# A change to a kernel

A Trainium2 kernel in Tile for eight cores. Each change is traced through the code before it is run; then its result is given, and at the end why.

## The inputs

From the reference program:

~~~python
D_MODEL = 1024
BATCH = 1
SEQ = 1024
DEPTH = 1
MIX_WIDTH = D_MODEL
POOL_WIDTH = MIX_WIDTH // 2
POOL_WINDOWS = (2, 4, 8, 16)
N_POOL_GROUPS = len(POOL_WINDOWS)
POOL_GROUP = POOL_WIDTH // N_POOL_GROUPS
NA_WIDTH = MIX_WIDTH - POOL_WIDTH
NA_HEAD_DIM = 64
NA_HEADS = NA_WIDTH // NA_HEAD_DIM
GRID_W = 64
WIN_ROWS = 8
WIN_COLS = 16
COL_BLOCK = 16
COL_BAND = 2 * WIN_COLS
N_COL_BLOCKS = GRID_W // COL_BLOCK
D_FF = 4 * D_MODEL
IN_WIDTH = POOL_WIDTH + 3 * NA_WIDTH
EPS = 1e-6
kernel_name = "hybrid_pool_neighbourhood_attn_block"
_drawn_inputs = setup_float32
def setup_float32(seed: int = 0) -> dict:
    key = jax.random.key(0)
    ks = jax.random.split(key, 12)
    f32 = jnp.float32
    x = jax.random.normal(ks[0], (BATCH, SEQ, D_MODEL), f32)
    norm_mix_g = 1.0 + 0.02 * jax.random.normal(ks[1], (DEPTH, D_MODEL), f32)
    w_in = jax.random.normal(ks[2], (DEPTH, D_MODEL, IN_WIDTH), f32) * D_MODEL ** -0.5
    w_pool = jax.random.normal(ks[3], (DEPTH, N_POOL_GROUPS, POOL_GROUP, POOL_GROUP), f32) * POOL_GROUP ** -0.5
    pool_scale = 1.0 + 0.1 * jax.random.normal(ks[4], (DEPTH, POOL_WIDTH), f32)
    rpb = 0.5 * jax.random.normal(ks[5], (DEPTH, NA_HEADS, 2 * WIN_ROWS - 1, 2 * WIN_COLS - 1), f32)
    w_out = jax.random.normal(ks[6], (DEPTH, MIX_WIDTH, D_MODEL), f32) * MIX_WIDTH ** -0.5
    norm_mlp_g = 1.0 + 0.02 * jax.random.normal(ks[7], (DEPTH, D_MODEL), f32)
    w_up = jax.random.normal(ks[8], (DEPTH, D_MODEL, D_FF), f32) * D_MODEL ** -0.5
    w_down = jax.random.normal(ks[9], (DEPTH, D_FF, D_MODEL), f32) * D_FF ** -0.5
    final_g = 1.0 + 0.02 * jax.random.normal(ks[10], (D_MODEL,), f32)
    return {"x": x, "norm_mix_g": norm_mix_g, "w_in": w_in, "w_pool": w_pool,
            "pool_scale": pool_scale, "rpb": rpb, "w_out": w_out,
            "norm_mlp_g": norm_mlp_g, "w_up": w_up, "w_down": w_down,
            "final_g": final_g}
def setup_float32(seed=0):
    import zlib
    import numpy as np
    out = dict(_drawn_inputs(seed))
    spreads = {}
    factors = {'norm_mix_g': 4.407, 'norm_mlp_g': 3.445, 'final_g': 2.916}
    for name, (base, spread) in spreads.items():
        noise = np.random.default_rng([zlib.crc32(name.encode()), seed]).standard_normal(out[name].shape)
        drawn = base * np.exp(spread * noise) if base else spread * noise
        out[name] = __import__('jax').numpy.asarray(drawn.astype(out[name].dtype))
    for name, factor in factors.items():
        out[name] = (out[name] * factor).astype(out[name].dtype)
    return out
def setup_inputs():
    return {k: jnp.asarray(v).astype(jnp.bfloat16) for k, v in setup_float32(0).items()}
~~~

## The kernel

This version passes the check below.

~~~python
import numpy as np
import ml_dtypes
import concourse.bass as bass
from concourse import mybir
ALL = ("core_a", "core_b", "hbm")
WINDOWS = (2, 4, 8, 16)
NEG = -1e30
EPS = 1e-6
def input_shard_spec():
    return {"x": (None, ALL, None), "rpb": (None, ALL, None, None)}
def pool_tables():
    T = 1024
    t = np.arange(T)
    tab = np.zeros((4, 128, 5, 128), np.float32)
    for g, w in enumerate(WINDOWS):
        lo = np.clip(t - w // 2, 0, T)
        hi = np.clip(t - w // 2 + w, 0, T)
        s = np.arange(T)[:, None]
        B = ((s >= lo[None]) & (s < hi[None])) / (hi - lo)[None].astype(np.float32)
        B = B - np.eye(T, dtype=np.float32)
        tab[g, :, 0] = B[0:128, 0:128]
        tab[g, :, 1] = B[128:256, 128:256]
        tab[g, :, 2] = B[896:1024, 896:1024]
        tab[g, :, 3] = B[128:256, 256:384]
        tab[g, :, 4] = B[256:384, 128:256]
    return tab.reshape(512, 640).astype(ml_dtypes.bfloat16)
def const_table():
    c = np.zeros((128, 128 + 128 + 64), np.float32)
    c[:, 0:128] = np.eye(128)
    for dc in range(31):
        c[dc, 128 + 78 - dc] = 1.0
    cols = np.arange(64)
    c0 = np.clip(cols - 8, 0, 48)
    ok = (cols[None] >= c0[:, None]) & (cols[None] < c0[:, None] + 16)
    m = np.where(ok, 0.0, NEG)
    c[0:64, 256:320] = m
    c[64:128, 256:320] = m
    return c.astype(ml_dtypes.bfloat16)
def kernel(tc, ins, outs):
    nc = tc.nc
    f32, bf = mybir.dt.float32, mybir.dt.bfloat16
    AF, OP, AX = mybir.ActivationFunctionType, mybir.AluOpType, mybir.AxisListType
    GROUPS = [list(range(8))]
    PE, ACT, DVE, POOL, SP = nc.tensor, nc.scalar, nc.vector, nc.gpsimd, nc.sync
    def after(a, b):
        tc.add_manual_dep(
            a.ins, b.ins.name,
            mybir.DependencyInfo(mybir.DependencyClass.Sync, mybir.DependencyReason.DATA),
            reason="order")
    ctab = nc.inline_tensor(const_table(), name="ctab")
    ptab = nc.inline_tensor(pool_tables(), name="ptab")
    pid = SP.partition_id()
    with tc.sbuf_pool(name="sb", bufs=1) as sb, tc.sbuf_pool(name="wk", bufs=2) as wk:
        x_sb = sb.tile([128, 1024], bf, name="x_sb")
        SP.dma_start(out=x_sb[:], in_=ins["x"][0])
        cst = sb.tile([128, 320], bf, name="cst")
        ACT.dma_start(out=cst[:], in_=ctab[:, :])
        ident = cst[:, 0:128]
        rp = sb.tile([15, 31], bf, name="rp")
        ACT.dma_start(out=rp[:], in_=ins["rpb"][0, 0])
        gv = sb.tile([20, 128], bf, name="gv")
        POOL.dma_start(out=gv[0:8, :], in_=ins["norm_mix_g"][0].rearrange("(a p) -> a p", p=128))
        POOL.dma_start(out=gv[8:16, :], in_=ins["norm_mlp_g"][0].rearrange("(a p) -> a p", p=128))
        POOL.dma_start(out=gv[16:20, :], in_=ins["pool_scale"][0].rearrange("(a p) -> a p", p=128))
        win = ins["w_in"][0].rearrange("(a p) f -> p a f", p=128)
        wqv = sb.tile([128, 2, 8, 128], bf, name="wqv", tag="w4")
        wqk, wvu = wqv[:, 0], wqv[:, 1]
        SP.dma_start(out=wqk[:, :, 0:64], in_=win[:, :, bass.ds(pid * 64 + 512, 64)])
        SP.dma_start(out=wqk[:, :, 64:128], in_=win[:, :, bass.ds(pid * 64 + 1024, 64)])
        SP.dma_start(out=wvu[:, :, 0:64], in_=win[:, :, bass.ds(pid * 64 + 1536, 64)])
        SP.dma_start(out=wvu[:, :, 64:128], in_=win[:, :, bass.ds(pid * 64, 64)])
        B = sb.tile([128, 5, 128], bf, name="B")
        SP.dma_start(out=B[:], in_=ptab[bass.ds((pid // 2) * 128, 128), :].rearrange("p (s t) -> p s t", s=5))
        wpool = sb.tile([64, 8, 128], bf, name="wpool")
        POOL.dma_start(out=wpool[:], in_=ins["w_pool"][0].rearrange("g (h c) d -> c (g h) d", h=2))
        gfin = sb.tile([128, 1024], bf, name="gfin")
        POOL.dma_start(out=gfin[:], in_=ins["final_g"][:].partition_broadcast(128))
        epst = sb.tile([128, 1], f32, name="epst")
        ss = sb.tile([128, 1], f32, name="ss")
        rstd = sb.tile([128, 1], f32, name="rstd")
        h = sb.tile([128, 1024], bf, name="h")
        ACT.activation(h[:], x_sb[:], AF.Square, scale=1.0 / 32, accum_out=ss[:])
        POOL.memset(epst[:], -0.5)
        DVE.tensor_scalar(ss[:], ss[:], EPS, None, OP.add)
        POOL.tensor_tensor(rstd[:], ss[:], epst[:], OP.pow)
        DVE.tensor_scalar(h[:], x_sb[:], rstd[:], None, OP.mult)
        g = sb.tile([128, 20], f32, name="g")
        hT = [sb.tile([128, 4, 128], bf, name=f"hT{i}") for i in range(2)]
        hAt = sb.tile([128, 2, 8, 4, 128], bf, name="hAt", tag="A")
        hA = [hAt[:, i] for i in range(2)]
        T2 = sb.tile([128, 16, 64], bf, name="T2")
        TI = sb.tile([128, 9, 64], bf, name="TI")
        rpT = sb.tile([31, 15], bf, name="rpT")
        qkT = sb.tile([64, 2, 1024], bf, name="qkT", tag="q4")
        qT, kT = qkT[:, 0], qkT[:, 1]
        vt = sb.tile([128, 8, 64], bf, name="vt")
        ut = sb.tile([128, 8, 64], bf, name="ut")
        with tc.psum_pool(name="p1", bufs=1) as pp:
            bps = pp.tile([128, 64, 16], f32, name="bps")
            tps = [pp.tile([128, 4, 128], bf, name=f"tps{i}") for i in range(2)]
            gps = pp.tile([128, 4, 128], bf, name="gps", tag="tps1")
            gp = pp.tile([128, 20], bf, name="gp", tag="tps0")
            PE.transpose(gp[:], gv[:], ident[0:20, 0:20])
            DVE.tensor_copy(g[:], gp[:])
            rps = pp.tile([31, 15], bf, name="rps", tag="tps1")
            PE.transpose(rps[:], rp[:], ident[0:15, 0:15])
            DVE.tensor_copy(rpT[:], rps[:])
            for k in range(64):
                sel = cst[0:31, 128 + 63 - k:128 + 127 - k]
                PE.matmul(bps[0:64, k, 0:15], sel, rpT[:], start=True, stop=True)
                PE.matmul(bps[64:128, k, 1:16], sel, rpT[:], start=True, stop=True)
            DVE.memset(T2[0:64, 15, :], NEG)
            DVE.memset(T2[64:128, 0, :], NEG)
            mask = cst[:, 256:320]
            DVE.tensor_tensor(T2[0:64, 0:15, :], bps[0:64, :, 0:15].rearrange("p k d -> p d k"),
                              mask[0:64].unsqueeze(1).to_broadcast([64, 15, 64]), OP.add)
            DVE.tensor_tensor(T2[64:128, 1:16, :], bps[64:128, :, 1:16].rearrange("p k d -> p d k"),
                              mask[64:128].unsqueeze(1).to_broadcast([64, 15, 64]), OP.add)
            POOL.tensor_copy(TI[:], T2[:, 3:12, :])
            POOL.memset(TI[0:64, 8, :], NEG)
            POOL.memset(TI[64:128, 0, :], NEG)
            POOL.tensor_tensor(wqk, wqk, g[:, 0:8].unsqueeze(2).to_broadcast([128, 8, 128]), OP.mult)
            POOL.tensor_tensor(wvu, wvu, g[:, 0:8].unsqueeze(2).to_broadcast([128, 8, 128]), OP.mult)
            hps = [pp.tile([128, 4, 128], bf, name=f"hps{i}", tag=f"tps{i}") for i in range(2)]
            ev = []
            for i in range(2):
                for a in range(4):
                    PE.transpose(hps[i][:, a, :], h[:, (4 * i + a) * 128:(4 * i + a + 1) * 128], ident)
            DVE.tensor_copy(hT[0][:], hps[0][:])
            last_ev = ACT.copy(hT[1][:], hps[1][:])
            with tc.collective(replica_groups=GROUPS, shared_outs=[hA[0], hA[1]], sems=2) as cc:
                for i in range(2):
                    inc = cc.remote_dma_broadcast_einops(hA[i], hT[i][:], remote_sem=cc.sems[i],
                                                         repeat="R p a t -> S p R a t")
                for i in range(2):
                    cc.wait_inc(cc.sems[i], inc, acquire=[hA[i]])
            qk = pp.tile([128, 2, 512], f32, name="qk")
            vu = pp.tile([128, 8, 128], f32, name="vu")
            for k in range(8):
                i, a = k // 4, k % 4
                for n in range(2):
                    PE.matmul(qk[:, n, :], wqk[:, k, :], hA[i][:, 4 * n:4 * n + 4, a, :], start=(k == 0), stop=(k == 7))
                for j in range(8):
                    PE.matmul(vu[:, j, :], hA[i][:, j, a, :], wvu[:, k, :], start=(k == 0 and j % 4 == 0), stop=(k == 7), skip_group_check=True)
            DVE.tensor_scalar(qT, qk[0:64].rearrange("p n t -> p (n t)"), 0.125, None, OP.mult)
            ACT.copy(kT, qk[64:128].rearrange("p n t -> p (n t)"))
            DVE.tensor_copy(vt[:], vu[:, :, 0:64])
            ACT.copy(ut[:], vu[:, :, 64:128])
        wout = sb.tile([128, 8, 1024], bf, name="wout")
        wo = ins["w_out"][0].rearrange("(a p) f -> p a f", p=128)
        d0 = SP.dma_start(out=wout[:, 0:4], in_=wo[:, 0:4])
        after(d0, last_ev)
        SP.dma_start(out=wout[:, 4:8], in_=wo[:, 4:8])
        wup4 = [sb.tile([128, 2, 8, 512], bf, name=f"wup{i}") for i in range(4)]
        wup = [wup4[i // 2][:, i % 2] for i in range(8)]
        wu = ins["w_up"][0].rearrange("(a p) f -> p a f", p=128)
        for i in range(8):
            for hh in range(2):
                SP.dma_start(out=wup[i][:, :, 256 * hh:256 * hh + 256], in_=wu[:, :, 512 * i + 256 * hh:512 * i + 256 * hh + 256])
        wdn = [sb.tile([128, 4, 1024], bf, name=f"wdn{i}") for i in range(8)]
        wd = ins["w_down"][0].rearrange("(a p) f -> p a f", p=128)
        for i in range(8):
            for hh in range(2):
                SP.dma_start(out=wdn[i][:, 2 * hh:2 * hh + 2], in_=wd[:, 4 * i + 2 * hh:4 * i + 2 * hh + 2])
        OT = sb.tile([64, 8, 128], bf, name="OT")
        Z = sb.tile([128, 9, 128], bf, name="Z")
        pT = sb.tile([64, 8, 128], bf, name="pT")
        Zp = sb.tile([64, 8, 128], bf, name="Zp")
        mixT = sb.tile([128, 4, 128], bf, name="mixT")
        x2 = sb.tile([128, 1024], f32, name="x2", tag="w4")
        x2b = sb.tile([128, 1024], bf, name="x2b", tag="h")
        with tc.psum_pool(name="p2", bufs=1, reuse_waits="tile") as pp:
            for half in range(2):
                pl = pp.tile([64, 4, 128], f32, name="pl", tag="misc", bufs=2)
                for jj in range(4):
                    j = 4 * half + jj
                    mid = 0 if j == 0 else (2 if j == 7 else 1)
                    PE.matmul(pl[:, jj, :], ut[:, j, :], B[:, mid, :], start=True, stop=False, skip_group_check=True)
                    if j > 0:
                        PE.matmul(pl[:, jj, :], ut[:, j - 1, :], B[:, 3, :], start=False, stop=(j == 7), skip_group_check=True)
                    if j < 7:
                        PE.matmul(pl[:, jj, :], ut[:, j + 1, :], B[:, 4, :], start=False, stop=True, skip_group_check=True)
                DVE.tensor_copy(pT[:, 4 * half:4 * half + 4, :], pl[:])
            with tc.collective(replica_groups=GROUPS, shared_outs=[Zp[:]], sems=1) as cc:
                inc = cc.remote_dma_broadcast_einops(Zp[:], pT[:], remote_sem=cc.sems[0], rearrange="R p S t -> S p R t")
                cc.wait_inc(cc.sems[0], inc, acquire=[Zp[:]])
            for j in range(8):
                r = 2 * j
                inter = 4 <= r <= 11
                k0 = min(max(r - 4, 0), 8) * 64
                nk = 576 if inter else 512
                S = pp.tile([128, 1024], f32, name="S", tag="S", bufs=2)
                PE.matmul(S[:, 0:512], qT[:, 128 * j:128 * j + 128], kT[:, k0:k0 + 512], start=True, stop=True)
                if inter:
                    PE.matmul(S[:, 512:576], qT[:, 128 * j:128 * j + 128], kT[:, k0 + 512:k0 + 576], start=True, stop=True)
                if inter:
                    bias = TI[:].rearrange("p a b -> p (a b)")
                else:
                    o = k0 // 64 - r + 7
                    bias = T2[:, o:o + 8, :].rearrange("p a b -> p (a b)")
                Sb = wk.tile([128, 576], f32, name="Sb")
                DVE.tensor_tensor(Sb[:, 0:nk], S[:, 0:nk], bias, OP.add)
                nmax = wk.tile([128, 1], f32, name="nmax")
                DVE.tensor_reduce(nmax[:], Sb[:, 0:nk], AX.X, OP.max, negate=True)
                P = wk.tile([128, 576], bf, name="P")
                sm = wk.tile([128, 1], f32, name="sm")
                ACT.activation(P[:, 0:nk], Sb[:, 0:nk], AF.Exp, bias=nmax[:], accum_out=sm[:])
                rec = wk.tile([128, 1], f32, name="rec")
                DVE.reciprocal(rec[:], sm[:])
                pt = pp.tile([128, 5, 128], bf, name="pt", tag="pt", bufs=2)
                for c in range(4):
                    PE.transpose(pt[:, c, :], P[:, 128 * c:128 * c + 128], ident)
                if inter:
                    PE.transpose(pt[0:64, 4, :], P[:, 512:576], ident)
                PT = wk.tile([128, 5, 128], bf, name="PT")
                ACT.copy(PT[:, 0:4], pt[:, 0:4])
                if inter:
                    DVE.tensor_copy(PT[0:64, 4], pt[0:64, 4])
                O = pp.tile([128, 64], f32, name="O", tag="misc", bufs=2)
                v0 = k0 // 128
                for c in range(4):
                    PE.matmul(O[:], PT[:, c, :], vt[:, v0 + c, :], start=(c == 0), stop=(c == 3 and not inter))
                if inter:
                    PE.matmul(O[:], PT[0:64, 4, :], vt[0:64, v0 + 4, :], start=False, stop=True)
                Ob = wk.tile([128, 64], bf, name="Ob")
                DVE.tensor_scalar(Ob[:], O[:], rec[:], None, OP.mult)
                ot = pp.tile([64, 128], bf, name="ot", tag="misc", bufs=2)
                PE.transpose(ot[:], Ob[:], ident)
                DVE.tensor_copy(OT[:, j, :], ot[:])
            with tc.collective(replica_groups=GROUPS, shared_outs=[Z[0:64, 1:9], Z[64:128, 0:8]], sems=1) as cc:
                inc = cc.remote_dma_broadcast_einops(Z[0:64, 1:9], OT[:], remote_sem=cc.sems[0], rearrange="R p S t -> S p R t")
                inc += cc.remote_dma_broadcast_einops(Z[64:128, 0:8], OT[:], remote_sem=cc.sems[0], rearrange="R p S t -> S p R t")
                cc.wait_inc(cc.sems[0], inc, acquire=[Z[0:64, 1:9], Z[64:128, 0:8]])
        with tc.psum_pool(name="p3", bufs=1, reuse_waits="tile") as pp:
            mx = pp.tile([128, 4, 128], f32, name="mx")
            for gi in range(4):
                for hh in range(2):
                    PE.matmul(mx[:, gi, :], wpool[:, 2 * gi + hh, :], Zp[:, 2 * gi + hh, :], start=(hh == 0), stop=(hh == 1), skip_group_check=True)
            DVE.tensor_tensor(mixT[:], mx[:], g[:, 16:20].unsqueeze(2).to_broadcast([128, 4, 128]), OP.mult)
            xp = pp.tile([128, 2, 512], f32, name="xp")
            for n in range(2):
                for gi in range(4):
                    PE.matmul(xp[:, n, :], mixT[:, gi, :], wout[:, gi, 512 * n:512 * n + 512], start=(gi == 0), stop=False)
            for n in range(2):
                for i in range(4):
                    PE.matmul(xp[:, n, :], Z[:, 2 * i + 1, :], wout[:, 4 + i, 512 * n:512 * n + 512], start=False, stop=(i == 3))
            for n in range(2):
                DVE.tensor_tensor(x2b[:, 512 * n:512 * n + 512], xp[:, n, :], x_sb[:, 512 * n:512 * n + 512], OP.add)
            for n in range(2):
                DVE.tensor_tensor(x2[:, 512 * n:512 * n + 512], xp[:, n, :], x_sb[:, 512 * n:512 * n + 512], OP.add)
            h2T = sb.tile([128, 8, 128], bf, name="h2T", tag="pT")
            junk = sb.tile([128, 1024], bf, name="junk", tag="wpool")
            for n in range(2):
                tp = pp.tile([128, 4, 128], bf, name="tp", bufs=2)
                for a in range(4):
                    PE.transpose(tp[:, a, :], x2b[:, 512 * n + 128 * a:512 * n + 128 * a + 128], ident)
                DVE.tensor_tensor(h2T[:, 4 * n:4 * n + 4, :], tp[:], g[:, 8 + 4 * n:12 + 4 * n].unsqueeze(2).to_broadcast([128, 4, 128]), OP.mult)
            ss2 = sb.tile([128, 1], f32, name="ss2")
            r2 = sb.tile([128, 1], f32, name="r2")
            ACT.activation(junk[:], x2[:], AF.Square, scale=1.0 / 32, accum_out=ss2[:])
            DVE.tensor_scalar(ss2[:], ss2[:], EPS, None, OP.add)
            DVE.reciprocal(r2[:], ss2[:])
            hid = sb.tile([128, 32, 128], bf, name="hid", tag="A")
            for i in range(8):
                up = pp.tile([128, 4, 128], f32, name="up", bufs=2)
                for f in range(4):
                    for k in range(8):
                        PE.matmul(up[:, f, :], wup[i][:, k, 128 * f:128 * f + 128], h2T[:, k, :], start=(k == 0), stop=(k == 7), skip_group_check=True)
                hs = hid[:, 4 * i:4 * i + 4, :].rearrange("p a t -> p (a t)")
                uv = up[:].rearrange("p a t -> p (a t)")
                rl = wk.tile([128, 512], bf, name="rl")
                ACT.activation(rl[:], uv, AF.Relu)
                DVE.scalar_tensor_tensor(hs, uv, 0.0, rl[:], OP.max, OP.mult)
            yp = pp.tile([128, 2, 512], f32, name="yp", tag="xp")
            for f in range(32):
                for n in range(2):
                    PE.matmul(yp[:, n, :], hid[:, f, :], wdn[f // 4][:, f % 4, 512 * n:512 * n + 512], start=(f == 0), stop=(f == 31))
            x3 = sb.tile([128, 1024], f32, name="x3", tag="q4")
            ss3 = sb.tile([128, 2], f32, name="ss3")
            for n in range(2):
                sl = slice(512 * n, 512 * n + 512)
                DVE.scalar_tensor_tensor(x3[:, sl], yp[:, n, :], r2[:], x2[:, sl], OP.mult, OP.add)
                ACT.activation(junk[:, sl], x3[:, sl], AF.Square, scale=1.0 / 32, accum_out=ss3[:, n:n + 1])
            s3 = sb.tile([128, 1], f32, name="s3")
            DVE.tensor_tensor(s3[:], ss3[:, 0:1], ss3[:, 1:2], OP.add)
            r3 = sb.tile([128, 1], f32, name="r3")
            DVE.tensor_scalar(s3[:], s3[:], EPS, None, OP.add)
            POOL.tensor_tensor(r3[:], s3[:], epst[:], OP.pow)
            fin = sb.tile([128, 1024], bf, name="fin", tag="T2")
            DVE.scalar_tensor_tensor(fin[:], x3[:], r3[:], gfin[:], OP.mult, OP.mult)
            fa = sb.tile([128, 8, 1024], bf, name="fa", tag="wup0")
            with tc.collective(replica_groups=GROUPS, shared_outs=[fa[:]], sems=1) as cc:
                inc = cc.remote_dma_broadcast_einops(fa[:], fin[:], remote_sem=cc.sems[0], repeat="R p f -> S p R f")
                cc.wait_inc(cc.sems[0], inc, acquire=[fa[:]])
            SP.dma_start(out=outs[0][0].rearrange("(r p) f -> p r f", p=128), in_=fa[:])
~~~

## The check

Each version is built for the chip and then run in the instruction-level simulator with its race detector on. The run must end, and the outputs must be finite and agree with the reference within bounds. A version can fail by a data race, a semaphore race, a deadlock, NaN or inf, wrong values, a read of memory that it has not written, or a refusal by the build. The simulator fills memory that was never written with NaN and refuses most reads of bytes that still belong to an earlier tile. Tile gives a tile its slot at its first write; tiles of one tag take their slots in the order in which the code first writes them, while other ready work may be reordered; a deadlock over slots is found when the kernel is built.

## Change 1, to the kernel above

~~~diff
--- before.py
+++ after.py
@@ -6,6 +6,7 @@
 WINDOWS = (2, 4, 8, 16)
 NEG = -1e30
 EPS = 1e-6
+BAND = (0, 8, 24, 32)
 def input_shard_spec():
     return {"x": (None, ALL, None), "rpb": (None, ALL, None, None)}
 def pool_tables():
@@ -24,22 +25,30 @@
         tab[g, :, 3] = B[128:256, 256:384]
         tab[g, :, 4] = B[256:384, 128:256]
     return tab.reshape(512, 640).astype(ml_dtypes.bfloat16)
+def mask_table():
+    m = np.zeros((8, 16, 2, 3, 12, 32), np.float32)
+    r = np.arange(8)
+    for hb in range(2):
+        qr = 8 * hb + r
+        r0 = np.clip(qr - 4, 0, 8)
+        kr = 4 * hb + np.arange(12)
+        rok = (kr[None] >= r0[:, None]) & (kr[None] < r0[:, None] + 8)
+        for p, jb in enumerate((0, 1, 3)):
+            qc = 16 * jb + np.arange(16)
+            c0 = np.clip(qc - 8, 0, 48)
+            kc = BAND[jb] + np.arange(32)
+            cok = (kc[None] >= c0[:, None]) & (kc[None] < c0[:, None] + 16)
+            ok = rok[:, None, :, None] & cok[None, :, None, :]
+            m[:, :, hb, p] = np.where(ok, 0.0, NEG)
+    return m.reshape(128, 6 * 384).astype(ml_dtypes.bfloat16)
 def const_table():
-    c = np.zeros((128, 128 + 128 + 64), np.float32)
-    c[:, 0:128] = np.eye(128)
-    for dc in range(31):
-        c[dc, 128 + 78 - dc] = 1.0
-    cols = np.arange(64)
-    c0 = np.clip(cols - 8, 0, 48)
-    ok = (cols[None] >= c0[:, None]) & (cols[None] < c0[:, None] + 16)
-    m = np.where(ok, 0.0, NEG)
-    c[0:64, 256:320] = m
-    c[64:128, 256:320] = m
-    return c.astype(ml_dtypes.bfloat16)
+    e = np.eye(128, dtype=np.float32)
+    c = [e] + [e.reshape(128, 2, 64)[:, :, b:b + 32].reshape(128, 64) for b in BAND]
+    return np.concatenate(c, 1).astype(ml_dtypes.bfloat16)
 def kernel(tc, ins, outs):
     nc = tc.nc
-    f32, bf = mybir.dt.float32, mybir.dt.bfloat16
-    AF, OP, AX = mybir.ActivationFunctionType, mybir.AluOpType, mybir.AxisListType
+    f32, bf, f32r = mybir.dt.float32, mybir.dt.bfloat16, mybir.dt.float32r
+    AF, OP, AX, ET = mybir.ActivationFunctionType, mybir.AluOpType, mybir.AxisListType, mybir.EngineType
     GROUPS = [list(range(8))]
     PE, ACT, DVE, POOL, SP = nc.tensor, nc.scalar, nc.vector, nc.gpsimd, nc.sync
     def after(a, b):
@@ -49,229 +58,269 @@
             reason="order")
     ctab = nc.inline_tensor(const_table(), name="ctab")
     ptab = nc.inline_tensor(pool_tables(), name="ptab")
+    mtab = nc.inline_tensor(mask_table(), name="mtab")
+    rpd = nc.dram_tensor("rpd", [24, 64], bf)
     pid = SP.partition_id()
-    with tc.sbuf_pool(name="sb", bufs=1) as sb, tc.sbuf_pool(name="wk", bufs=2) as wk:
+    with tc.sbuf_pool(name="sb", bufs=1) as sb, tc.sbuf_pool(name="wk", bufs=2) as wk, \
+            tc.manual_schedule(engines={ET.PE, ET.Activation, ET.DVE, ET.Pool, ET.SP}):
         x_sb = sb.tile([128, 1024], bf, name="x_sb")
         SP.dma_start(out=x_sb[:], in_=ins["x"][0])
-        cst = sb.tile([128, 320], bf, name="cst")
+        cst = sb.tile([128, 384], bf, name="cst")
         ACT.dma_start(out=cst[:], in_=ctab[:, :])
         ident = cst[:, 0:128]
-        rp = sb.tile([15, 31], bf, name="rp")
-        ACT.dma_start(out=rp[:], in_=ins["rpb"][0, 0])
-        gv = sb.tile([20, 128], bf, name="gv")
-        POOL.dma_start(out=gv[0:8, :], in_=ins["norm_mix_g"][0].rearrange("(a p) -> a p", p=128))
-        POOL.dma_start(out=gv[8:16, :], in_=ins["norm_mlp_g"][0].rearrange("(a p) -> a p", p=128))
-        POOL.dma_start(out=gv[16:20, :], in_=ins["pool_scale"][0].rearrange("(a p) -> a p", p=128))
+        gB = sb.tile([128, 1024], bf, name="gB", tag="wpool")
+        SP.dma_start(out=gB[:], in_=ins["norm_mix_g"][:].partition_broadcast(128).rearrange("p a d -> p (a d)"))
+        pad = sb.tile([24, 64], bf, name="pad")
+        mhalf = sb.tile([128, 1], f32, name="mhalf")
+        DVE.memset(pad[:], 0.0)
+        DVE.memset(mhalf[:], -0.5)
+        POOL.dma_start(out=pad[4:19, 16:47], in_=ins["rpb"][0, 0])
+        gv = sb.tile([12, 128], bf, name="gv")
+        POOL.dma_start(out=gv[0:8, :], in_=ins["norm_mlp_g"][0].rearrange("(a p) -> a p", p=128))
+        POOL.dma_start(out=gv[8:12, :], in_=ins["pool_scale"][0].rearrange("(a p) -> a p", p=128))
+        POOL.dma_start(out=rpd[:, :], in_=pad[:])
         win = ins["w_in"][0].rearrange("(a p) f -> p a f", p=128)
-        wqv = sb.tile([128, 2, 8, 128], bf, name="wqv", tag="w4")
+        wqv = sb.tile([128, 2, 8, 128], bf, name="wqv")
         wqk, wvu = wqv[:, 0], wqv[:, 1]
         SP.dma_start(out=wqk[:, :, 0:64], in_=win[:, :, bass.ds(pid * 64 + 512, 64)])
         SP.dma_start(out=wqk[:, :, 64:128], in_=win[:, :, bass.ds(pid * 64 + 1024, 64)])
         SP.dma_start(out=wvu[:, :, 0:64], in_=win[:, :, bass.ds(pid * 64 + 1536, 64)])
         SP.dma_start(out=wvu[:, :, 64:128], in_=win[:, :, bass.ds(pid * 64, 64)])
-        B = sb.tile([128, 5, 128], bf, name="B")
-        SP.dma_start(out=B[:], in_=ptab[bass.ds((pid // 2) * 128, 128), :].rearrange("p (s t) -> p s t", s=5))
-        wpool = sb.tile([64, 8, 128], bf, name="wpool")
-        POOL.dma_start(out=wpool[:], in_=ins["w_pool"][0].rearrange("g (h c) d -> c (g h) d", h=2))
-        gfin = sb.tile([128, 1024], bf, name="gfin")
-        POOL.dma_start(out=gfin[:], in_=ins["final_g"][:].partition_broadcast(128))
-        epst = sb.tile([128, 1], f32, name="epst")
+        bt = sb.tile([128, 6, 12, 32], bf, name="bt")
+        SP.dma_start(out=bt[:], in_=mtab[:, :].rearrange("p (s a b) -> p s a b", s=6, a=12))
         ss = sb.tile([128, 1], f32, name="ss")
         rstd = sb.tile([128, 1], f32, name="rstd")
         h = sb.tile([128, 1024], bf, name="h")
+        xg = sb.tile([128, 1024], f32, name="xg", tag="f4")
         ACT.activation(h[:], x_sb[:], AF.Square, scale=1.0 / 32, accum_out=ss[:])
-        POOL.memset(epst[:], -0.5)
+        DVE.tensor_tensor(xg[:], x_sb[:], gB[:], OP.mult)
         DVE.tensor_scalar(ss[:], ss[:], EPS, None, OP.add)
-        POOL.tensor_tensor(rstd[:], ss[:], epst[:], OP.pow)
-        DVE.tensor_scalar(h[:], x_sb[:], rstd[:], None, OP.mult)
-        g = sb.tile([128, 20], f32, name="g")
-        hT = [sb.tile([128, 4, 128], bf, name=f"hT{i}") for i in range(2)]
-        hAt = sb.tile([128, 2, 8, 4, 128], bf, name="hAt", tag="A")
-        hA = [hAt[:, i] for i in range(2)]
-        T2 = sb.tile([128, 16, 64], bf, name="T2")
-        TI = sb.tile([128, 9, 64], bf, name="TI")
-        rpT = sb.tile([31, 15], bf, name="rpT")
-        qkT = sb.tile([64, 2, 1024], bf, name="qkT", tag="q4")
-        qT, kT = qkT[:, 0], qkT[:, 1]
+        POOL.tensor_tensor(rstd[:], ss[:], mhalf[:], OP.pow)
+        DVE.tensor_scalar(h[:, 0:512], xg[:, 0:512], rstd[:], None, OP.mult)
+        ACT.activation(h[:, 512:1024], xg[:, 512:1024], AF.Copy, scale=rstd[:])
+        g = sb.tile([128, 12], f32, name="g")
+        hT = sb.tile([128, 4, 2, 128], bf, name="hT")
+        hAt = sb.tile([128, 4, 8, 2, 128], bf, name="hAt", tag="A")
+        U = sb.tile([128, 16, 48], bf, name="U")
+        qT = sb.tile([64, 8, 128], f32r, name="qT")
+        kT = sb.tile([64, 16, 64], f32r, name="kT", tag="q4")
         vt = sb.tile([128, 8, 64], bf, name="vt")
+        vb = sb.tile([128, 4, 4, 64], bf, name="vb")
         ut = sb.tile([128, 8, 64], bf, name="ut")
-        with tc.psum_pool(name="p1", bufs=1) as pp:
-            bps = pp.tile([128, 64, 16], f32, name="bps")
-            tps = [pp.tile([128, 4, 128], bf, name=f"tps{i}") for i in range(2)]
-            gps = pp.tile([128, 4, 128], bf, name="gps", tag="tps1")
-            gp = pp.tile([128, 20], bf, name="gp", tag="tps0")
-            PE.transpose(gp[:], gv[:], ident[0:20, 0:20])
-            DVE.tensor_copy(g[:], gp[:])
-            rps = pp.tile([31, 15], bf, name="rps", tag="tps1")
-            PE.transpose(rps[:], rp[:], ident[0:15, 0:15])
-            DVE.tensor_copy(rpT[:], rps[:])
-            for k in range(64):
-                sel = cst[0:31, 128 + 63 - k:128 + 127 - k]
-                PE.matmul(bps[0:64, k, 0:15], sel, rpT[:], start=True, stop=True)
-                PE.matmul(bps[64:128, k, 1:16], sel, rpT[:], start=True, stop=True)
-            DVE.memset(T2[0:64, 15, :], NEG)
-            DVE.memset(T2[64:128, 0, :], NEG)
-            mask = cst[:, 256:320]
-            DVE.tensor_tensor(T2[0:64, 0:15, :], bps[0:64, :, 0:15].rearrange("p k d -> p d k"),
-                              mask[0:64].unsqueeze(1).to_broadcast([64, 15, 64]), OP.add)
-            DVE.tensor_tensor(T2[64:128, 1:16, :], bps[64:128, :, 1:16].rearrange("p k d -> p d k"),
-                              mask[64:128].unsqueeze(1).to_broadcast([64, 15, 64]), OP.add)
-            POOL.tensor_copy(TI[:], T2[:, 3:12, :])
-            POOL.memset(TI[0:64, 8, :], NEG)
-            POOL.memset(TI[64:128, 0, :], NEG)
-            POOL.tensor_tensor(wqk, wqk, g[:, 0:8].unsqueeze(2).to_broadcast([128, 8, 128]), OP.mult)
-            POOL.tensor_tensor(wvu, wvu, g[:, 0:8].unsqueeze(2).to_broadcast([128, 8, 128]), OP.mult)
-            hps = [pp.tile([128, 4, 128], bf, name=f"hps{i}", tag=f"tps{i}") for i in range(2)]
-            ev = []
-            for i in range(2):
-                for a in range(4):
-                    PE.transpose(hps[i][:, a, :], h[:, (4 * i + a) * 128:(4 * i + a + 1) * 128], ident)
-            DVE.tensor_copy(hT[0][:], hps[0][:])
-            last_ev = ACT.copy(hT[1][:], hps[1][:])
-            with tc.collective(replica_groups=GROUPS, shared_outs=[hA[0], hA[1]], sems=2) as cc:
-                for i in range(2):
-                    inc = cc.remote_dma_broadcast_einops(hA[i], hT[i][:], remote_sem=cc.sems[i],
-                                                         repeat="R p a t -> S p R a t")
-                for i in range(2):
-                    cc.wait_inc(cc.sems[i], inc, acquire=[hA[i]])
-            qk = pp.tile([128, 2, 512], f32, name="qk")
-            vu = pp.tile([128, 8, 128], f32, name="vu")
-            for k in range(8):
-                i, a = k // 4, k % 4
-                for n in range(2):
-                    PE.matmul(qk[:, n, :], wqk[:, k, :], hA[i][:, 4 * n:4 * n + 4, a, :], start=(k == 0), stop=(k == 7))
-                for j in range(8):
-                    PE.matmul(vu[:, j, :], hA[i][:, j, a, :], wvu[:, k, :], start=(k == 0 and j % 4 == 0), stop=(k == 7), skip_group_check=True)
-            DVE.tensor_scalar(qT, qk[0:64].rearrange("p n t -> p (n t)"), 0.125, None, OP.mult)
-            ACT.copy(kT, qk[64:128].rearrange("p n t -> p (n t)"))
-            DVE.tensor_copy(vt[:], vu[:, :, 0:64])
-            ACT.copy(ut[:], vu[:, :, 64:128])
-        wout = sb.tile([128, 8, 1024], bf, name="wout")
-        wo = ins["w_out"][0].rearrange("(a p) f -> p a f", p=128)
-        d0 = SP.dma_start(out=wout[:, 0:4], in_=wo[:, 0:4])
-        after(d0, last_ev)
-        SP.dma_start(out=wout[:, 4:8], in_=wo[:, 4:8])
-        wup4 = [sb.tile([128, 2, 8, 512], bf, name=f"wup{i}") for i in range(4)]
-        wup = [wup4[i // 2][:, i % 2] for i in range(8)]
-        wu = ins["w_up"][0].rearrange("(a p) f -> p a f", p=128)
-        for i in range(8):
-            for hh in range(2):
-                SP.dma_start(out=wup[i][:, :, 256 * hh:256 * hh + 256], in_=wu[:, :, 512 * i + 256 * hh:512 * i + 256 * hh + 256])
-        wdn = [sb.tile([128, 4, 1024], bf, name=f"wdn{i}") for i in range(8)]
-        wd = ins["w_down"][0].rearrange("(a p) f -> p a f", p=128)
-        for i in range(8):
-            for hh in range(2):
-                SP.dma_start(out=wdn[i][:, 2 * hh:2 * hh + 2], in_=wd[:, 4 * i + 2 * hh:4 * i + 2 * hh + 2])
         OT = sb.tile([64, 8, 128], bf, name="OT")
         Z = sb.tile([128, 9, 128], bf, name="Z")
         pT = sb.tile([64, 8, 128], bf, name="pT")
         Zp = sb.tile([64, 8, 128], bf, name="Zp")
+        wout = sb.tile([128, 8, 1024], bf, name="wout")
+        wup4 = [sb.tile([128, 2, 8, 512], bf, name=f"wup{i}") for i in range(4)]
+        wup = [wup4[i // 2][:, i % 2] for i in range(8)]
+        wdn = [sb.tile([128, 4, 1024], bf, name=f"wdn{i}") for i in range(8)]
+        wo = ins["w_out"][0].rearrange("(a p) f -> p a f", p=128)
+        wu = ins["w_up"][0].rearrange("(a p) f -> p a f", p=128)
+        wd = ins["w_down"][0].rearrange("(a p) f -> p a f", p=128)
+        chunks = [(wout[:, 2 * i:2 * i + 2], wo[:, 2 * i:2 * i + 2]) for i in range(4)]
+        for i in range(16):
+            hh = i % 2
+            chunks.append((wup[i // 2][:, :, 256 * hh:256 * hh + 256], wu[:, :, 256 * i:256 * i + 256]))
+        for i in range(16):
+            chunks.append((wdn[i // 2][:, 2 * (i % 2):2 * (i % 2) + 2], wd[:, 2 * i:2 * i + 2]))
+        chunks = iter(chunks)
+        def bulk(n, ev=None):
+            for _ in range(n):
+                o, s = next(chunks)
+                d = SP.dma_start(out=o, in_=s)
+                if ev is not None:
+                    after(d, ev)
+        cm = tc.collective(replica_groups=GROUPS, sems=6,
+                           shared_outs=[hAt[:], Zp[:], Z[0:64, 1:9], Z[64:128, 0:8]])
+        cc = cm.__enter__()
+        with tc.psum_pool(name="p1", bufs=1) as pp:
+            hps = [pp.tile([128, 2, 128], bf, name=f"hps{i}") for i in range(4)]
+            for i in range(4):
+                for a in range(2):
+                    PE.transpose(hps[i][:, a, :], h[:, (2 * i + a) * 128:(2 * i + a + 1) * 128], ident)
+                ev = DVE.tensor_copy(hT[:, i], hps[i][:]) if i < 2 else ACT.copy(hT[:, i], hps[i][:])
+            for i in range(4):
+                inc = cc.remote_dma_broadcast_einops(hAt[:, i], hT[:, i], remote_sem=cc.sems[i],
+                                                     repeat="R p a t -> S p R a t")
+            for i in range(4):
+                cc.wait_inc(cc.sems[i], inc, acquire=[hAt[:, i]])
+            gp = pp.tile([128, 12], bf, name="gp", tag="hps0")
+            PE.transpose(gp[:], gv[:], ident[0:12, 0:12])
+            DVE.tensor_copy(g[:], gp[:])
+            for r in range(8):
+                src = bass.AP(tensor=rpd, offset=(7 - r) * 64 + 15, ap=[[-1, 16], [64, 16], [1, 48]])
+                d = SP.dma_start(out=U[16 * r:16 * r + 16], in_=src)
+                after(d, ev)
+            B = sb.tile([128, 5, 128], bf, name="B")
+            SP.dma_start(out=B[:], in_=ptab[bass.ds((pid // 2) * 128, 128), :].rearrange("p (s t) -> p s t", s=5))
+            wpool = sb.tile([64, 8, 128], bf, name="wpool")
+            bulk(4)
+            for gi in range(4):
+                SP.dma_start(out=wpool[:, 2 * gi:2 * gi + 2], in_=ins["w_pool"][0, gi].rearrange("(h c) d -> c h d", h=2))
+            qk = pp.tile([128, 2, 512], f32, name="qk")
+            vu = pp.tile([128, 8, 128], f32, name="vu")
+            for k in range(8):
+                i, a = k // 2, k % 2
+                for n in range(2):
+                    m = PE.matmul(qk[:, n, :], wqk[:, k, :], hAt[:, i, 4 * n:4 * n + 4, a, :], start=(k == 0), stop=(k == 7))
+                if k == 0:
+                    bulk(2, m)
+                if k == 4:
+                    bulk(2, m)
+                for j in range(8):
+                    PE.matmul(vu[:, j, :], hAt[:, i, j, a, :], wvu[:, k, :], start=(k == 0 and j % 4 == 0), stop=(k == 7), skip_group_check=True)
+            for hb in range(2):
+                DVE.tensor_scalar(qT[:, 4 * hb:4 * hb + 4].rearrange("p j (r c) -> p j r c", r=8),
+                                  qk[0:64, hb].rearrange("p (r j c) -> p j r c", r=8, j=4), 0.125, None, OP.mult)
+                ACT.copy(kT[:, 8 * hb:8 * hb + 8], qk[64:128, hb].rearrange("p (r c) -> p r c", r=8))
+            for s in range(6):
+                hb, pt_ = s // 3, s % 3
+                e = DVE
+                e.tensor_tensor(bt[:, s], bt[:, s], U[:, (4, 0)[hb]:(16, 12)[hb], (16, 8, 0)[pt_]:(48, 40, 32)[pt_]], OP.add)
+            ACT.copy(vt[:], vu[:, :, 0:64])
+            ACT.copy(ut[:], vu[:, :, 64:128])
         mixT = sb.tile([128, 4, 128], bf, name="mixT")
-        x2 = sb.tile([128, 1024], f32, name="x2", tag="w4")
-        x2b = sb.tile([128, 1024], bf, name="x2b", tag="h")
         with tc.psum_pool(name="p2", bufs=1, reuse_waits="tile") as pp:
-            for half in range(2):
-                pl = pp.tile([64, 4, 128], f32, name="pl", tag="misc", bufs=2)
+            S, P, sm, rec, pt, PT, O, Ob, ot = ({} for _ in range(9))
+            def fA(j):
+                hb, jb = j // 4, j % 4
+                S[j] = pp.tile([128, 384], f32, name="S", tag="S", bufs=3)
+                PE.matmul(S[j][:], qT[:, j, :],
+                          kT[:, 4 * hb:4 * hb + 12, BAND[jb]:BAND[jb] + 32], start=True, stop=False)
+                m = PE.matmul(S[j][:], ident, bt[:, 3 * hb + (0, 1, 1, 2)[jb]].rearrange("p a b -> p (a b)"), start=False, stop=True)
+                if 1 <= j <= 6:
+                    bulk(1, m)
+            def fM(j):
+                nm = wk.tile([128, 1], f32, name="nm", bufs=3)
+                DVE.tensor_reduce(nm[:], S[j][:], AX.X, OP.max, negate=True)
+                P[j] = wk.tile([128, 384], bf, name="P", bufs=3)
+                sm[j] = wk.tile([128, 1], f32, name="sm", bufs=3)
+                ACT.activation(P[j][:], S[j][:], AF.Exp, bias=nm[:], accum_out=sm[j][:])
+            def fB(j):
+                pt[j] = pp.tile([128, 3, 128], bf, name="pt", tag="pt", bufs=2)
+                for c in range(3):
+                    PE.transpose(pt[j][:, c, :], P[j][:, 128 * c:128 * c + 128], ident)
+            def fBc(j):
+                PT[j] = wk.tile([128, 3, 128], bf, name="PT", bufs=2)
+                ACT.copy(PT[j][:], pt[j][:])
+            def fR(j):
+                rec[j] = wk.tile([128, 1], f32, name="rec", bufs=3)
+                DVE.reciprocal(rec[j][:], sm[j][:])
+            def fC(j):
+                hb, jb = j // 4, j % 4
+                O[j] = pp.tile([128, 64], f32, name="O", tag="misc", bufs=2)
+                for c in range(3):
+                    PE.matmul(O[j][:], PT[j][:, c, :], vb[:, jb, hb + c, :], start=(c == 0), stop=(c == 2))
+                Ob[j] = wk.tile([128, 64], bf, name="Ob")
+                DVE.tensor_scalar(Ob[j][:], O[j][:], rec[j][:], None, OP.mult)
+            def fD(j):
+                hb, jb = j // 4, j % 4
+                ot[j] = pp.tile([64, 128], bf, name="ot", tag="misc", bufs=2)
+                PE.transpose(ot[j][:], Ob[j][:], ident)
+                o = OT[:, 4 * hb:4 * hb + 4].rearrange("p s (r c) -> p s r c", r=2)[:, :, :, 16 * jb:16 * jb + 16]
+                DVE.tensor_copy(o, ot[j][:].rearrange("p (s r c) -> p s r c", s=4, r=2))
+            def pooled(half):
+                pl = pp.tile([64, 4, 128], f32, name="pl", tag="pl", bufs=1)
                 for jj in range(4):
                     j = 4 * half + jj
                     mid = 0 if j == 0 else (2 if j == 7 else 1)
-                    PE.matmul(pl[:, jj, :], ut[:, j, :], B[:, mid, :], start=True, stop=False, skip_group_check=True)
+                    PE.matmul(pl[:, jj, :], ut[:, j, :], B[:, mid, :], start=(jj == 0), stop=False, skip_group_check=True)
                     if j > 0:
                         PE.matmul(pl[:, jj, :], ut[:, j - 1, :], B[:, 3, :], start=False, stop=(j == 7), skip_group_check=True)
                     if j < 7:
                         PE.matmul(pl[:, jj, :], ut[:, j + 1, :], B[:, 4, :], start=False, stop=True, skip_group_check=True)
-                DVE.tensor_copy(pT[:, 4 * half:4 * half + 4, :], pl[:])
-            with tc.collective(replica_groups=GROUPS, shared_outs=[Zp[:]], sems=1) as cc:
-                inc = cc.remote_dma_broadcast_einops(Zp[:], pT[:], remote_sem=cc.sems[0], rearrange="R p S t -> S p R t")
-                cc.wait_inc(cc.sems[0], inc, acquire=[Zp[:]])
-            for j in range(8):
-                r = 2 * j
-                inter = 4 <= r <= 11
-                k0 = min(max(r - 4, 0), 8) * 64
-                nk = 576 if inter else 512
-                S = pp.tile([128, 1024], f32, name="S", tag="S", bufs=2)
-                PE.matmul(S[:, 0:512], qT[:, 128 * j:128 * j + 128], kT[:, k0:k0 + 512], start=True, stop=True)
-                if inter:
-                    PE.matmul(S[:, 512:576], qT[:, 128 * j:128 * j + 128], kT[:, k0 + 512:k0 + 576], start=True, stop=True)
-                if inter:
-                    bias = TI[:].rearrange("p a b -> p (a b)")
-                else:
-                    o = k0 // 64 - r + 7
-                    bias = T2[:, o:o + 8, :].rearrange("p a b -> p (a b)")
-                Sb = wk.tile([128, 576], f32, name="Sb")
-                DVE.tensor_tensor(Sb[:, 0:nk], S[:, 0:nk], bias, OP.add)
-                nmax = wk.tile([128, 1], f32, name="nmax")
-                DVE.tensor_reduce(nmax[:], Sb[:, 0:nk], AX.X, OP.max, negate=True)
-                P = wk.tile([128, 576], bf, name="P")
-                sm = wk.tile([128, 1], f32, name="sm")
-                ACT.activation(P[:, 0:nk], Sb[:, 0:nk], AF.Exp, bias=nmax[:], accum_out=sm[:])
-                rec = wk.tile([128, 1], f32, name="rec")
-                DVE.reciprocal(rec[:], sm[:])
-                pt = pp.tile([128, 5, 128], bf, name="pt", tag="pt", bufs=2)
-                for c in range(4):
-                    PE.transpose(pt[:, c, :], P[:, 128 * c:128 * c + 128], ident)
-                if inter:
-                    PE.transpose(pt[0:64, 4, :], P[:, 512:576], ident)
-                PT = wk.tile([128, 5, 128], bf, name="PT")
-                ACT.copy(PT[:, 0:4], pt[:, 0:4])
-                if inter:
-                    DVE.tensor_copy(PT[0:64, 4], pt[0:64, 4])
-                O = pp.tile([128, 64], f32, name="O", tag="misc", bufs=2)
-                v0 = k0 // 128
-                for c in range(4):
-                    PE.matmul(O[:], PT[:, c, :], vt[:, v0 + c, :], start=(c == 0), stop=(c == 3 and not inter))
-                if inter:
-                    PE.matmul(O[:], PT[0:64, 4, :], vt[0:64, v0 + 4, :], start=False, stop=True)
-                Ob = wk.tile([128, 64], bf, name="Ob")
-                DVE.tensor_scalar(Ob[:], O[:], rec[:], None, OP.mult)
-                ot = pp.tile([64, 128], bf, name="ot", tag="misc", bufs=2)
-                PE.transpose(ot[:], Ob[:], ident)
-                DVE.tensor_copy(OT[:, j, :], ot[:])
-            with tc.collective(replica_groups=GROUPS, shared_outs=[Z[0:64, 1:9], Z[64:128, 0:8]], sems=1) as cc:
-                inc = cc.remote_dma_broadcast_einops(Z[0:64, 1:9], OT[:], remote_sem=cc.sems[0], rearrange="R p S t -> S p R t")
-                inc += cc.remote_dma_broadcast_einops(Z[64:128, 0:8], OT[:], remote_sem=cc.sems[0], rearrange="R p S t -> S p R t")
-                cc.wait_inc(cc.sems[0], inc, acquire=[Z[0:64, 1:9], Z[64:128, 0:8]])
+                (DVE.tensor_copy if half else ACT.copy)(pT[:, 4 * half:4 * half + 4, :], pl[:])
+            fA(0)
+            fA(1)
+            fM(0)
+            for b in range(4):
+                if b % 2 == 0:
+                    vps = pp.tile([128, 2, 256], f32, name="vps", tag="misc", bufs=2)
+                for par in range(2):
+                    PE.matmul(vps[64 * par:64 * par + 64, b % 2, :], cst[:, 128 + 64 * b:192 + 64 * b],
+                              vt[:, par::2, :], start=(b % 2 == 0), stop=True, skip_group_check=True)
+                if b % 2 == 1:
+                    o = vb[:, b - 1:b + 1].rearrange("p b g c -> p b (g c)")
+                    (DVE.tensor_copy if b == 1 else ACT.copy)(o, vps[:])
+            fM(1)
+            for s in range(10):
+                if s < 8:
+                    fB(s)
+                    fR(s)
+                if s + 2 < 8:
+                    fA(s + 2)
+                    fM(s + 2)
+                if s < 8:
+                    fBc(s)
+                if 1 <= s < 9:
+                    fC(s - 1)
+                if s >= 2:
+                    fD(s - 2)
+                if s == 2:
+                    pooled(0)
+                if s == 3:
+                    pooled(1)
+                    inc = cc.remote_dma_broadcast_einops(Zp[:], pT[:], remote_sem=cc.sems[4], rearrange="R p S t -> S p R t")
+                    cc.wait_inc(cc.sems[4], inc, acquire=[Zp[:]])
+            inc = cc.remote_dma_broadcast_einops(Z[0:64, 1:9], OT[:], remote_sem=cc.sems[5], rearrange="R p S t -> S p R t")
+            inc += cc.remote_dma_broadcast_einops(Z[64:128, 0:8], OT[:], remote_sem=cc.sems[5], rearrange="R p S t -> S p R t")
+            trig = cc.last_trigger
+            cc.wait_inc(cc.sems[5], inc, acquire=[Z[0:64, 1:9], Z[64:128, 0:8]])
+        cm.__exit__(None, None, None)
+        gfin = sb.tile([128, 1024], bf, name="gfin")
+        x2 = sb.tile([128, 1024], f32, name="x2", tag="f4")
+        x2b = sb.tile([128, 1024], bf, name="x2b", tag="h")
+        h2T = sb.tile([128, 8, 128], bf, name="h2T", tag="pT")
         with tc.psum_pool(name="p3", bufs=1, reuse_waits="tile") as pp:
-            mx = pp.tile([128, 4, 128], f32, name="mx")
+            mx = pp.tile([128, 4, 128], f32, name="mx", tag="up", bufs=2)
             for gi in range(4):
                 for hh in range(2):
                     PE.matmul(mx[:, gi, :], wpool[:, 2 * gi + hh, :], Zp[:, 2 * gi + hh, :], start=(hh == 0), stop=(hh == 1), skip_group_check=True)
-            DVE.tensor_tensor(mixT[:], mx[:], g[:, 16:20].unsqueeze(2).to_broadcast([128, 4, 128]), OP.mult)
+            DVE.tensor_tensor(mixT[:], mx[:], g[:, 8:12].unsqueeze(2).to_broadcast([128, 4, 128]), OP.mult)
             xp = pp.tile([128, 2, 512], f32, name="xp")
             for n in range(2):
+                PE.matmul(xp[:, n, :], ident, x_sb[:, 512 * n:512 * n + 512], start=True, stop=False)
                 for gi in range(4):
-                    PE.matmul(xp[:, n, :], mixT[:, gi, :], wout[:, gi, 512 * n:512 * n + 512], start=(gi == 0), stop=False)
+                    PE.matmul(xp[:, n, :], mixT[:, gi, :], wout[:, gi, 512 * n:512 * n + 512], start=False, stop=False)
             for n in range(2):
                 for i in range(4):
-                    PE.matmul(xp[:, n, :], Z[:, 2 * i + 1, :], wout[:, 4 + i, 512 * n:512 * n + 512], start=False, stop=(i == 3))
-            for n in range(2):
-                DVE.tensor_tensor(x2b[:, 512 * n:512 * n + 512], xp[:, n, :], x_sb[:, 512 * n:512 * n + 512], OP.add)
-            for n in range(2):
-                DVE.tensor_tensor(x2[:, 512 * n:512 * n + 512], xp[:, n, :], x_sb[:, 512 * n:512 * n + 512], OP.add)
-            h2T = sb.tile([128, 8, 128], bf, name="h2T", tag="pT")
-            junk = sb.tile([128, 1024], bf, name="junk", tag="wpool")
+                    m = PE.matmul(xp[:, n, :], Z[:, 2 * i + 1, :], wout[:, 4 + i, 512 * n:512 * n + 512], start=False, stop=(i == 3))
+                if n == 0:
+                    bulk(22, m)
+                    SP.dma_start(out=gfin[:], in_=ins["final_g"][:].partition_broadcast(128))
+            DVE.tensor_copy(x2b[:, 0:512], xp[:, 0, :])
+            ACT.copy(x2b[:, 512:1024], xp[:, 1, :])
             for n in range(2):
                 tp = pp.tile([128, 4, 128], bf, name="tp", bufs=2)
                 for a in range(4):
                     PE.transpose(tp[:, a, :], x2b[:, 512 * n + 128 * a:512 * n + 128 * a + 128], ident)
-                DVE.tensor_tensor(h2T[:, 4 * n:4 * n + 4, :], tp[:], g[:, 8 + 4 * n:12 + 4 * n].unsqueeze(2).to_broadcast([128, 4, 128]), OP.mult)
+                if n == 0:
+                    DVE.tensor_tensor(h2T[:, 0:4, :], tp[:], g[:, 0:4].unsqueeze(2).to_broadcast([128, 4, 128]), OP.mult)
+                else:
+                    for a in range(4):
+                        ACT.activation(h2T[:, 4 + a, :], tp[:, a, :], AF.Copy, scale=g[:, 4 + a:5 + a])
             ss2 = sb.tile([128, 1], f32, name="ss2")
             r2 = sb.tile([128, 1], f32, name="r2")
+            junk = sb.tile([128, 1024], bf, name="junk", tag="Zp")
+            DVE.tensor_copy(x2[:], xp[:].rearrange("p a b -> p (a b)"))
             ACT.activation(junk[:], x2[:], AF.Square, scale=1.0 / 32, accum_out=ss2[:])
             DVE.tensor_scalar(ss2[:], ss2[:], EPS, None, OP.add)
             DVE.reciprocal(r2[:], ss2[:])
             hid = sb.tile([128, 32, 128], bf, name="hid", tag="A")
             for i in range(8):
-                up = pp.tile([128, 4, 128], f32, name="up", bufs=2)
-                for f in range(4):
-                    for k in range(8):
-                        PE.matmul(up[:, f, :], wup[i][:, k, 128 * f:128 * f + 128], h2T[:, k, :], start=(k == 0), stop=(k == 7), skip_group_check=True)
+                up = pp.tile([128, 4, 128], f32, name="up", tag="up", bufs=2)
+                for kh in range(2):
+                    for f in range(4):
+                        for k in range(4 * kh, 4 * kh + 4):
+                            PE.matmul(up[:, f, :], wup[i][:, k, 128 * f:128 * f + 128], h2T[:, k, :],
+                                      start=(k == 0 and f == 0), stop=(k == 7), skip_group_check=True)
                 hs = hid[:, 4 * i:4 * i + 4, :].rearrange("p a t -> p (a t)")
                 uv = up[:].rearrange("p a t -> p (a t)")
                 rl = wk.tile([128, 512], bf, name="rl")
                 ACT.activation(rl[:], uv, AF.Relu)
                 DVE.scalar_tensor_tensor(hs, uv, 0.0, rl[:], OP.max, OP.mult)
-            yp = pp.tile([128, 2, 512], f32, name="yp", tag="xp")
+            yp = pp.tile([128, 2, 512], f32, name="yp")
             for f in range(32):
                 for n in range(2):
                     PE.matmul(yp[:, n, :], hid[:, f, :], wdn[f // 4][:, f % 4, 512 * n:512 * n + 512], start=(f == 0), stop=(f == 31))
@@ -282,11 +331,10 @@
                 DVE.scalar_tensor_tensor(x3[:, sl], yp[:, n, :], r2[:], x2[:, sl], OP.mult, OP.add)
                 ACT.activation(junk[:, sl], x3[:, sl], AF.Square, scale=1.0 / 32, accum_out=ss3[:, n:n + 1])
             s3 = sb.tile([128, 1], f32, name="s3")
-            DVE.tensor_tensor(s3[:], ss3[:, 0:1], ss3[:, 1:2], OP.add)
+            DVE.scalar_tensor_tensor(s3[:], ss3[:, 0:1], EPS, ss3[:, 1:2], OP.add, OP.add)
             r3 = sb.tile([128, 1], f32, name="r3")
-            DVE.tensor_scalar(s3[:], s3[:], EPS, None, OP.add)
-            POOL.tensor_tensor(r3[:], s3[:], epst[:], OP.pow)
-            fin = sb.tile([128, 1024], bf, name="fin", tag="T2")
+            POOL.tensor_tensor(r3[:], s3[:], mhalf[:], OP.pow)
+            fin = sb.tile([128, 1024], bf, name="fin", tag="OT")
             DVE.scalar_tensor_tensor(fin[:], x3[:], r3[:], gfin[:], OP.mult, OP.mult)
             fa = sb.tile([128, 8, 1024], bf, name="fa", tag="wup0")
             with tc.collective(replica_groups=GROUPS, shared_outs=[fa[:]], sems=1) as cc:
~~~

### Trace

1. The diff, in order.
- Tables: `BAND` and `mask_table` are new; `const_table` becomes identity plus four selectors, 384 columns.
- Prologue: DRAM scratch `rpd` [24,64], `manual_schedule` on five engines, `gB` (tag `wpool`), `pad`, `mhalf`, `gv` of 12 rows, `wqv` without tag `w4`, `bt`, `xg` (tag `f4`).
- Tiles: `U`, `qT`/`kT` in float32r, `vb`; weight loads become 36 `chunks` issued by `bulk`.
- One collective with six semaphores covers `hAt`, `Zp` and `Z`.
- Attention is cut into column blocks, software pipelined over `s`.
- The tail: residual through PE, `mx` in tag `up`, `yp` in its own banks, `junk` in tag `Zp`, `fin` in tag `OT`.

2. Is the bias gather in bounds and right? `offset=(7 - r) * 64 + 15, ap=[[-1, 16], [64, 16], [1, 48]]`: r=7, c=15 starts at 0; r=0, c=0 ends at 448+15+960+47=1470, below 1536. U[16r+c,a,b] is pad[7-r+a, 15-c+b], and rpb sits at pad[4+dr,16+dc]. For hb=0, dr=a'-r+7 gives a=a'+4, slice 4:16. For hb=1 the keys start at row 4, so a=a', slice 0:12. Columns: jb=0 gives b'+16, jb=1 and 2 give b'+8, jb=3 gives b'. The slices `(16, 8, 0)[pt_]` match.

3. Who orders the read of `rpd`? `POOL.dma_start(out=rpd[:, :], in_=pad[:])` writes it; the SP loads read it through a raw `bass.AP(tensor=rpd, ...)`. The line `after(d, ev)` orders them only behind the ACT copy of `hT[:, 3]`, which does not depend on that store. The order therefore rests on dependency tracking of a DRAM tensor, which no printed line shows. This remains a possible race, not a shown one.

4. Mask and layout. `bt` row r*16+c matches the `qT` order `p j r c`. Jb=1 has c0-BAND = 0..15, and jb=2 the same, so sharing index 1 is right. The keys are 12×32=384, three chunks of four rows. Selector b picks tokens 64*r2+BAND+c; `vt[:, par::2]` gives image rows 4g+2par+r2 on partition 64*par+32*r2+c. The slice `vb[:, jb, hb + c, :]` starts at row 4 for hb=1, as `kT[:, 4 * hb:4 * hb + 12, ...]` does. The `OT` write splits eight rows into s=4, r=2. Values agree.

5. PSUM flags. `vps` starts only on even b. Its two halves lie in different quadrants, and the next b finds clear bits in columns 256..511 and overwrites. `pooled` with `start=(jj == 0)` and `up` with `start=(k == 0 and f == 0)` work the same way. The Trainium skill's PSUM page states this overwrite-when-clear behaviour and a clear over the whole bank × quadrant.

6. PSUM space. p1: four `hps`, two `qk`, two `vu`, 8 banks. p2: S 3, pt 2, misc 2, pl 1, 8 banks. p3: up 2, xp 2, tp 2, yp 2, 8 banks. All fit exactly.

7. Can the fixed order deadlock? Misc slots: vps0 A, vps1 B, O0 A at s=1, O1 B and ot0 A at s=2, O2 B and ot1 A at s=3. Each predecessor's reader (`Ob`, the `OT` copy) is issued earlier. At s=5, S[7] takes the slot of S[4], whose Exp was emitted at s=2. At the end s=9 runs only `fD(7)`. On SP, `U`, `B`, the first `wout` chunks and `wpool` precede every chunk that waits on PE in the matmul loop. No cycle appears.

8. Chunks: 4+2+2+6+22=36, equal to 4+16+16. Every weight piece is loaded, with 256*i landing in `wup[i // 2]`.

9. Operands. float32r meets float32r in the score matmul; the bf16 `ident` matmul then adds to the same fp32 bank. Pool reads only SBUF. `pad` is zeroed before its partial load, and `junk` fits `Zp`, 2048 bytes each. `OT` is last read by its send, so `fin` must wait on it; that is a tile dependency. These close.

10. Does SBUF still fit? Growth is visible: `wqv` no longer shares with `x2`, and `bt`, float32r `qT`, `vb` and `U` are new. Bytes per partition in `sb`, each tag at its largest:
- x_sb 2048, cst 768, wpool 2048, pad 128, gv 256: 5248.
- wqv 4096, bt 4608, h 2048, f4 4096, hT 2048: 22144.
- A 16384, U 1536, qT 4096, q4 4096: 48256.
- vt 1024, vb 2048, ut 1024, OT 2048, Z 2304, pT 2048, Zp 2048: 60800.
- wout 16384, wup 65536, wdn 65536: 208256.
- B 1280, mixT 1024, gfin 2048: 212608.

In `wk`: P 3×768=2304, PT 2×768=1536, Ob 2×128=256, rl 2×1024=2048, together 6144. The sum is 218752 before `g`, `ss3` and the `[128, 1]` tiles.

11. Against what limit? The Trainium skill's SBUF page gives 224 KiB active and about 208 KiB usable after the descriptor scratch, that is 212992. The new sum is above it by 5760. As a check on the counting, the passing kernel by the same method: x_sb, cst, rp and gv 3006; w4 4096; B 1280; wpool, gfin, h and hT 8192; A 16384; T2, TI and rpT 3230; q4 4096; vt and ut 2048; weights 147456; OT, Z, pT, Zp and mixT 9472; total 199260. Its `wk` is 4608+2304+2560+256+2048=11776, giving 211036, just under 212992. The method is consistent with a pass there, and the Pool queue still issues DMAs that need the scratch.

12. Could a shared tag hide the excess? `xg`/`x2`, `gB`/`wpool`, `h`/`x2b`, `pT`/`h2T`, `hAt`/`hid`, `kT`/`x3`, `OT`/`fin`, `Zp`/`junk` and `wup0`/`fa` were each counted once. `wqv`, `bt`, `U`, `qT`, `vb` and `gfin` have tags of their own. No further overlap is written. Only a builder that gives more than the stated usable size would accept the total.

13. Weighing. The arithmetic, layouts, banks and engine order hold. Two concerns remain: the unshown ordering of `rpd`, and an SBUF total near 213.6 KiB against about 208 KiB. The space fault would be met first, at build and on every schedule. The forecast is a refusal for lack of space, with real doubt over the exact size the builder allows.

Verdict before the run: the build refuses it (chance of passing: 42 in 100).

### Result

The version was refused by the build.

~~~text
ValueError: Not enough space for pool "sb" with 207.9375 kb per partition, max_allocated=0 in MemoryType.SB. There was 207.8740234375 kb per partition left
Pool allocated at kernel.py:80
~~~

## Trying a fix

Steps 10 and 11 found this. The message's 207.9375 kb is "sb" alone, 212928 bytes with small tiles padded; 207.8740234375 kb, about 212863, was left. "wk" needs about 6432 more, so roughly 6500 must go. Private tags on `qT`, `vb` and `gfin` leave dead slots unused.

~~~diff
--- before.py
+++ after.py
@@ -103,8 +103,8 @@
         hAt = sb.tile([128, 4, 8, 2, 128], bf, name="hAt", tag="A")
         U = sb.tile([128, 16, 48], bf, name="U")
-        qT = sb.tile([64, 8, 128], f32r, name="qT")
+        qT = sb.tile([64, 8, 128], f32r, name="qT", tag="f4")
         kT = sb.tile([64, 16, 64], f32r, name="kT", tag="q4")
         vt = sb.tile([128, 8, 64], bf, name="vt")
-        vb = sb.tile([128, 4, 4, 64], bf, name="vb")
+        vb = sb.tile([128, 4, 4, 64], bf, name="vb", tag="h")
         ut = sb.tile([128, 8, 64], bf, name="ut")
         OT = sb.tile([64, 8, 128], bf, name="OT")
@@ -269,5 +269,5 @@
             cc.wait_inc(cc.sems[5], inc, acquire=[Z[0:64, 1:9], Z[64:128, 0:8]])
         cm.__exit__(None, None, None)
-        gfin = sb.tile([128, 1024], bf, name="gfin")
+        gfin = sb.tile([128, 1024], bf, name="gfin", tag="wqv")
         x2 = sb.tile([128, 1024], f32, name="x2", tag="f4")
         x2b = sb.tile([128, 1024], bf, name="x2b", tag="h")
~~~

The tags save 4096, 2048 and 2048 bytes: "sb" falls to 204736, with "wk" about 211168, some 1695 below the limit. The lifetimes `xg`, `qT`, `x2`; `h`, `vb`, `x2b`; and `wqv`, `gfin` follow one another, all with local readers, so no slot cycle is expected. What remains is what the refusal hid: the ordering of `rpd` through a raw `bass.AP`, and the float32r operands, neither yet run. Chance of passing: 66 in 100.

The patched version was refused by the build.

~~~text
ValueError: I-195: neuron-cc cannot compile the DMA traced at kernel.py:153. Its source access pattern on rpd is [[-1, 16], [64, 16], [1, 48]] ([step, count] in elements, after Bass reshaped it to match the other side), starting at element 463. Dim 0 has a step of -1, and only a later dim may step backwards through DRAM. Issue one DMA for each step of dim 0, or copy in forward order and reorder afterwards (a matmul with a flipped identity reverses the partitions of finite values).
~~~

### A second try, on top of the first

The first try's cause was right and its tags closed it: the space message is gone, and a fault it hid shows. The message names the read of `rpd` into `U`. Element 463 is 7*64+15, the start for r=0; dim 0, which carries the 16 partitions, steps by -1. Change 1 wrote `ap=[[-1, 16], [64, 16], [1, 48]]`, and all eight passes of the r loop share it. A forward read puts pad[7-r+a, c+b] on partition 16r+c, so every group of 16 query columns arrives reversed. The repair can reverse the mask rows alike and undo both at one place. The bias already enters `S` through an `ident` matmul, so a block-flipped identity there restores the order without another instruction; queries, keys and outputs stay untouched.

~~~diff
--- before.py
+++ after.py
@@ -35,5 +35,5 @@
         rok = (kr[None] >= r0[:, None]) & (kr[None] < r0[:, None] + 8)
         for p, jb in enumerate((0, 1, 3)):
-            qc = 16 * jb + np.arange(16)
+            qc = 16 * jb + 15 - np.arange(16)
             c0 = np.clip(qc - 8, 0, 48)
             kc = BAND[jb] + np.arange(32)
@@ -45,4 +45,5 @@
     e = np.eye(128, dtype=np.float32)
     c = [e] + [e.reshape(128, 2, 64)[:, :, b:b + 32].reshape(128, 64) for b in BAND]
+    c.append(e.reshape(8, 16, 128)[:, ::-1].reshape(128, 128))
     return np.concatenate(c, 1).astype(ml_dtypes.bfloat16)
 def kernel(tc, ins, outs):
@@ -66,5 +67,5 @@
         x_sb = sb.tile([128, 1024], bf, name="x_sb")
         SP.dma_start(out=x_sb[:], in_=ins["x"][0])
-        cst = sb.tile([128, 384], bf, name="cst")
+        cst = sb.tile([128, 512], bf, name="cst")
         ACT.dma_start(out=cst[:], in_=ctab[:, :])
         ident = cst[:, 0:128]
@@ -150,5 +151,5 @@
             DVE.tensor_copy(g[:], gp[:])
             for r in range(8):
-                src = bass.AP(tensor=rpd, offset=(7 - r) * 64 + 15, ap=[[-1, 16], [64, 16], [1, 48]])
+                src = bass.AP(tensor=rpd, offset=(7 - r) * 64, ap=[[1, 16], [64, 16], [1, 48]])
                 d = SP.dma_start(out=U[16 * r:16 * r + 16], in_=src)
                 after(d, ev)
@@ -189,5 +190,5 @@
                 PE.matmul(S[j][:], qT[:, j, :],
                           kT[:, 4 * hb:4 * hb + 12, BAND[jb]:BAND[jb] + 32], start=True, stop=False)
-                m = PE.matmul(S[j][:], ident, bt[:, 3 * hb + (0, 1, 1, 2)[jb]].rearrange("p a b -> p (a b)"), start=False, stop=True)
+                m = PE.matmul(S[j][:], cst[:, 384:512], bt[:, 3 * hb + (0, 1, 1, 2)[jb]].rearrange("p a b -> p (a b)"), start=False, stop=True)
                 if 1 <= j <= 6:
                     bulk(1, m)
~~~

Dim 0 now steps by 1, and the reads span elements 0 to 1470 of 1536. The flip is its own transpose and moves finite values only, -1e30 included, so the bias should be unchanged. `cst` grows by 256 bytes, to about 211424 in all, still 1439 below the limit. Unproven are the ordering of the overlapping `rpd` reads behind the Pool store, and the float32r matmul; either could still fail after the build. Chance of passing: 73 in 100.

The patched version passed the check.

The pass confirms that the pools fit, that the build accepts the forward read and that the flipped bias agrees within bounds; the patched version was not run on a chip. It cures both faults for the check and keeps all of the change. It gives up three private slots, whose later tiles now wait for the earlier ones' last uses, and 256 bytes for the flip. No run tested a tag alone.

## Why change 1 failed

The space rule is that a pool needs the sum of its tags, each at its largest and times its buffers, and the message sets the limit. Before the change, `x2` reused the slot of `wqv`, and the larger attention buffers did not exist.

The second rule comes from the build's refusal: a DMA may not step backwards through DRAM in dim 0. A DMA's SBUF side takes its partitions from dim 0, as the Trainium skill's page "DMA: Bandwidth & Descriptors" states, so a gather that reverses the order of partitions puts its backward step just there. The earlier kernel read no table back from DRAM: it placed the shifts with matmuls against slices of `cst`. A forward gather with the reversal moved to a matmul on PE keeps the same bias.

On a chip. The build refuses this version, so no program exists and nothing reaches a chip.

The trace in hindsight. The forecast of a refusal for lack of space was right, and steps 10 to 12 decided it: their sums recount, and the padded small tiles close them onto the message. The builder's limit is 129 bytes below the figure that step 11 used. Step 2 took the gather's bounds and values rightly but did not ask whether neuron-cc accepts a step of -1 in dim 0; the space fault hid that refusal. Step 3's doubt is settled for the check: the patched version adds no dependency between the store to `rpd` and its loads, and it passes with the race detector on.

To carry over. When a change adds tiles or removes shared tags in a nearly full SBUF pool, add up each tag at its largest, times its buffers and with small tiles rounded to 32 bytes, over both pools, against the usable size. For a hand-built access pattern, check that dim 0 does not step backwards through DRAM, as well as the bounds: one refusal can hide the next.
